# A change to a kernel

A Trainium2 kernel in Tile. Each change is traced through the code before it is run; then its result is given, and at the end why.

## The inputs

From the reference program:

~~~python
D_MODEL = 1024
BATCH = 1
SEQ = 1024
DEPTH = 1
GRID_W = 64
CTX_LEN = 256
NA_HEADS = 8
NA_DH = 64
NA_W = NA_HEADS * NA_DH
NA_KH = 8
NA_KW = 16
GDN_HEADS = 4
GDN_DK = 128
GDN_DV = 128
GDN_W = GDN_HEADS * GDN_DV
GDN_QKV_W = 2 * GDN_HEADS * GDN_DK + GDN_W
GDN_CHUNK = 64
CONV_K = 5
ROPE_AXIS_DIM = GDN_DK // 2
ROPE_BASE = 10000.0
EPS = 1e-6
MIX_W = NA_W + GDN_W
IN_WIDTHS = (NA_W, NA_W, NA_W, NA_W, GDN_QKV_W, GDN_W, 2 * GDN_HEADS, 2 * GDN_HEADS)
IN_DIM = sum(IN_WIDTHS)
IN_SPLITS = tuple(int(s) for s in np.cumsum(IN_WIDTHS)[:-1])
kernel_name = 'hybrid_natten_gdn_diffusion_block'
_drawn_inputs = setup_inputs
def setup_inputs(seed: int = 0) -> dict:
    key = jax.random.key(seed)
    ks = jax.random.split(key, 16)
    f32 = jnp.float32
    nrm = lambda kk, shape, s: jax.random.normal(kk, shape, f32) * s
    x = nrm(ks[0], (BATCH, SEQ, D_MODEL), 1.0)
    c = nrm(ks[1], (BATCH, D_MODEL), 1.0)
    ctx = nrm(ks[2], (BATCH, CTX_LEN, D_MODEL), 1.0)
    c_ctx = nrm(ks[3], (D_MODEL,), 1.0)
    w_ada = nrm(ks[4], (DEPTH, D_MODEL, 3 * D_MODEL), 0.5 * D_MODEL ** -0.5)
    b_ada = nrm(ks[5], (DEPTH, 3 * D_MODEL), 0.01)
    g_pre = 1.0 + nrm(ks[6], (DEPTH, D_MODEL), 0.02)
    g_post = 1.0 + nrm(ks[7], (DEPTH, D_MODEL), 0.02)
    w_in = nrm(ks[8], (DEPTH, D_MODEL, IN_DIM), D_MODEL ** -0.5)
    conv_w = nrm(ks[9], (DEPTH, CONV_K, GDN_QKV_W), CONV_K ** -0.5)
    rpb = nrm(ks[10], (DEPTH, NA_HEADS, 2 * NA_KH - 1, 2 * NA_KW - 1), 0.1)
    A_log = jnp.log(jax.random.uniform(ks[11], (DEPTH, 2, GDN_HEADS), f32, 1.0, 16.0))
    dt = jnp.exp(jax.random.uniform(ks[12], (DEPTH, 2, GDN_HEADS), f32,
                                    math.log(1e-3), math.log(1e-1)))
    dt_bias = dt + jnp.log(-jnp.expm1(-dt))
    gdn_norm_w = 1.0 + nrm(ks[13], (DEPTH, GDN_DV), 0.02)
    w_out = nrm(ks[14], (DEPTH, MIX_W, D_MODEL), MIX_W ** -0.5)
    return {'x': x, 'c': c, 'ctx': ctx, 'c_ctx': c_ctx, 'w_ada': w_ada, 'b_ada': b_ada,
            'g_pre': g_pre, 'g_post': g_post, 'w_in': w_in, 'conv_w': conv_w, 'rpb': rpb,
            'A_log': A_log, 'dt_bias': dt_bias, 'gdn_norm_w': gdn_norm_w, 'w_out': w_out}
def setup_inputs(seed=0):
    import zlib
    import numpy as np
    out = dict(_drawn_inputs(seed))
    spreads = {}
    factors = {'b_ada': 4.821, 'g_pre': 6.551, 'g_post': 8.0, 'rpb': 8.0, 'gdn_norm_w': 8.0}
    for name, (base, spread) in spreads.items():
        noise = np.random.default_rng([zlib.crc32(name.encode()), seed]).standard_normal(out[name].shape)
        drawn = base * np.exp(spread * noise) if base else spread * noise
        out[name] = jnp.asarray(drawn.astype(out[name].dtype))
    for name, factor in factors.items():
        out[name] = (out[name] * factor).astype(out[name].dtype)
    return out
~~~

## The kernel

This version passes the check below. Parts that the changes do not touch are left out, as marked.

~~~python
import math
from contextlib import ExitStack
import ml_dtypes
import numpy as np
import concourse.bass as bass
import concourse.tile as tile
from concourse import mybir
from concourse._compat import with_exitstack
F32 = mybir.dt.float32
F32R = mybir.dt.float32r
I32 = mybir.dt.int32
AF = mybir.ActivationFunctionType
ALU = mybir.AluOpType
AX = mybir.AxisListType
PSUM = bass.MemoryType.PSUM
DRAM = bass.MemoryType.DRAM
P = 128
D = 1024
S = 1024
CT = 256
KC = 8
EPS = 1e-6
NEG = -1.0e30
NCOLS = (24, 32, 32, 24)
KCOL0 = (0, 8, 24, 40)
GCOL0 = (8, 0, 0, 0)
CTYPE = (0, 1, 1, 2)
GW = 497
RPB_FRONT = 136
RPB_LEN = 136 + 3720 + 136
SKEW = RPB_LEN + 240
def host_consts():
# ... lines 33 to 36 left out
    masks = []
    a = np.arange(P) // 16
    c = np.arange(P) % 16
    for rt in range(2):
# ... lines 41 to 44 left out
        for ct in (0, 1, 3):
# ... lines 46 to 59 left out
    cr, sr, cc, sc = (f(z.astype(np.float64)).astype(np.float32)
                      for z, f in ((ar, np.cos), (ar, np.sin), (ac, np.cos), (ac, np.sin)))
# ... lines 62 to 65 left out
    return {
        "c128": np.ascontiguousarray(c128),
        "masks": np.concatenate(masks, axis=1).astype(ml_dtypes.bfloat16),
        "rope": np.ascontiguousarray(np.stack([rc, rs], axis=1)),
    }
MOFF = {}
# ... lines 72 to 76 left out
MTOT = _o
# ... lines 78 to 97 left out
def bc(ap, shape):
    return ap.to_broadcast(shape)
W_ORDER = [3, 0, 1, 2, 4, 5, 6, 7]
M_TAGS = {3: ("k", "v"), 7: ("kt", "kt")}
class K:
    def __init__(self, tc, I, out, dbg=None):
        self.tc, self.nc, self.I, self.out = tc, tc.nc, I, out
        self.dbg = dbg or {}
        self.gate = None
    def load(self, dst, src):
        r = self.nc.sync.dma_start(dst, src)
        self.last_load = r.ins.name
        if self.gate:
            self.tc.add_manual_dep(r.ins, self.gate, mybir.DependencyInfo(mybir.DependencyClass.NoSync,
                                   mybir.DependencyReason.DATA), reason="order of loads")
    def dump(self, name, ap):
        if name in self.dbg:
            self.nc.sync.dma_start(self.dbg[name], ap)
    def rsqrt(self, pool, x, n, tag):
        nc = self.nc
        y = pool.tile([P, n], F32, name=f"rq_y_{tag}", tag=f"rq_y{n}")
        t = pool.tile([P, n], F32, name=f"rq_t_{tag}", tag=f"rq_t{n}")
        nc.vector.tensor_scalar(t.bitcast(I32), x.bitcast(I32), 1, None, ALU.logical_shift_right)
        nc.vector.tensor_scalar(y.bitcast(I32), t.bitcast(I32), -1.0, float(0x5F3759DF), ALU.mult, ALU.add)
        for _ in range(3):
            nc.vector.tensor_tensor(t, y, y, ALU.mult)
            nc.vector.scalar_tensor_tensor(t, t, -0.5, x, ALU.mult, ALU.mult)
            nc.vector.scalar_tensor_tensor(y, t, 1.5, y, ALU.add, ALU.mult)
        return y
    def setup(self, ctx):
        tc, nc, I = self.tc, self.nc, self.I
        self.cp = ctx.enter_context(tc.tile_pool(name="cp", bufs=1, side="left"))
        self.dp = ctx.enter_context(tc.tile_pool(name="dp", bufs=1, space=DRAM))
        cp = self.cp
        c128 = cp.tile([P, 3 * P + 2], F32, name="c128")
# ... lines 133 to 137 left out
        self.cols = cp.tile([P, 117], F32, name="cols")
        self.gg_dram = self.dp.tile([1, D], F32, name="gg_dram")
        self.nwh = cp.tile([P, 1], F32, name="nwh")
        self.ones = cp.tile([P, 1], F32, name="ones")
        nc.gpsimd.memset(self.ones, 1.0)
    def phase0(self):
        tc, nc, I = self.tc, self.nc, self.I
        cp = self.cp
        self.hh = self.hp.tile([P, KC, S], F32R, name="hh")
        self.hl = self.hp.tile([P, KC, S], F32R, name="hl")
        self.chh = self.hp.tile([P, KC, CT], F32R, name="chh")
        self.chl = self.hp.tile([P, KC, CT], F32R, name="chl")
        np_, vp, ps = self.np, self.vp, self.ps
        self.v_dram = self.dp.tile([4, 64, 4, 512], F32, name="v_dram")
        self.gates = np_.tile([P, 10, 16], F32, name="gates")
        self.vcx = np_.tile([P, 2, 512], F32, name="vcx")
        with tc.tile_pool(name="p0", bufs=1, side="right", reuse_waits="tile") as p0:
            vt = p0.tile([P, P], F32, name="vt")
            nc.sync.dma_start(vt[:117], I["vecs"])
            pv = ps.tile([P, 512], F32, name="pv", tag="ta", bufs=3)
# ... lines 158 to 161 left out
            th = p0.tile([P, 16], F32, name="th")
            sc = self.sc = self.np.tile([P, 8, 32], F32, name="sc")
# ... lines 164 to 168 left out
            ss = p0.tile([P, 10], F32, name="ss")
            raw = p0.tile([P, KC, 512], F32, name="raw")
            xt = {}
            def load_x(t):
                x = p0.tile([P, D], F32, name=f"x{t}", tag="x", bufs=5)
                src = I["cx"][t * P:(t + 1) * P, :] if t < 2 else I["x"][(t - 2) * P:(t - 1) * P, :]
                self.load(x, src)
                sq = p0.tile([P, D], F32, name=f"sq{t}", tag="sq", bufs=1)
                nc.scalar.activation(sq, x, AF.Square, accum_out=ss[:, t:t + 1])
                xt[t] = x
            def norm_group(ts):
                n = len(ts)
                for t in ts:
                    if t not in xt:
                        load_x(t)
                var = p0.tile([P, 4], F32, name=f"var{ts[0]}", tag="var", bufs=2)
                nc.vector.tensor_scalar(var[:, :n], ss[:, ts[0]:ts[0] + n], 1.0 / D, EPS, ALU.mult, ALU.add)
                if n < 4:
                    nc.vector.memset(var[:, n:4], 1.0)
                r = self.rsqrt(p0, var, 4, f"x{ts[0]}")
                for i, t in enumerate(ts):
                    nc.vector.tensor_scalar(xt[t], xt[t], r[:, i:i + 1], None, ALU.mult)
            def turn(ts, k):
                pt = ps.tile([P, 512], F32, name=f"pt{ts[0]}_{k}", tag=("ta", "tb")[k % 2], bufs=3 - k % 2)
                for i, t in enumerate(ts):
                    nc.tensor.transpose(pt[:, i * P:(i + 1) * P], xt[t][:, k * P:(k + 1) * P], self.ident)
                return pt
            def modulate(src, hi, lo, k, w):
                m = hi.shape[-1]
                rw = raw[:, k, :m]
                nc.vector.tensor_scalar(rw, src, am[:, k, w:w + 1], ab[k // 4][:, 0, k % 4, w:w + 1],
                                        ALU.mult, ALU.add)
                nc.scalar.copy(hi, rw)
                eng = nc.gpsimd if k % 2 else nc.vector
                eng.tensor_tensor(lo, rw, hi.bitcast(F32), ALU.subtract)
# ... lines 204 to 207 left out
            am = p0.tile([P, 8, 2], F32, name="am")
            ab = []
            for hf in range(2):
                par = [ps.tile([P, 512], F32, name=f"par{hf}{n}", tag="pj", bufs=3) for n in range(2)]
                for k2 in range(4):
                    wt = p0.tile([P, 2, 2, 512], F32, name=f"wada{hf}{k2}", tag="wada", bufs=3)
# ... lines 214 to 224 left out
                rows = p0.tile([P, 2, 512], F32, name=f"rows{hf}", tag="rows", bufs=1)
                nc.vector.tensor_copy(rows[:, 0, :], par[0])
                nc.scalar.copy(rows[:, 1, :], par[1])
                pa = ps.tile([P, 512], F32, name=f"pa{hf}", tag="pj", bufs=3)[:, :16].rearrange(
# ... lines 229 to 232 left out
                abh = p0.tile([P, 2, 4, 2], F32, name=f"ab{hf}")
# ... lines 234 to 258 left out
        self.g_dram = self.dp.tile([P, SKEW], F32, name="g_dram")
        gd = self.g_dram[:, :]
# ... lines 261 to 263 left out
        self.gate = None
    def res_gate(self, cv, ps, q):
        nc, I = self.nc, self.I
        n = 256 * q
        st = lambda nm: self.wp.tile([P, 512], F32, name=nm, tag="st", bufs=4)
        acc = cv.tile([P, 256], F32, name=f"gacc{q}", tag="gacc", bufs=1)
# ... lines 270 to 284 left out
        pg = ps.tile([P, 512], F32, name=f"pg{q}", tag="ta", bufs=3)
# ... lines 286 to 289 left out
    def load_w(self, pool, c0, n, tag, bufs=(3, 4, 4), halves=2, load=None):
# ... lines 291 to 293 left out
        for kh in range(halves):
            wt = lambda c, dt, nb: pool.tile([P, 528], dt, name=f"w{c}_{tag}_{kh}", tag=f"w{c}", bufs=nb)[
# ... lines 296 to 309 left out
    def mm_chan(self, ps, w, hh, hl, t0, n, perm=False):
        nc = self.nc
        his, los = w
        for k in range(KC):
            wh, wl = his[k], los[k]
            xh, xl = hh[:, k, t0:t0 + n], hl[:, k, t0:t0 + n]
            if perm:
                xh, xl = (v.rearrange("p (a t c) -> p t a c", a=8, t=4) for v in (xh, xl))
            nc.tensor.matmul(ps, wh, xh, start=(k == 0), stop=False)
            nc.tensor.matmul(ps, wh, xl, start=False, stop=False)
            nc.tensor.matmul(ps, wl, xh, start=False, stop=(k == KC - 1))
    def mm_tok(self, ps, w, c0, n, xsel):
        nc = self.nc
        his, los = w
        for k in range(KC):
            wh, wl = his[k][:, c0:c0 + n], los[k][:, c0:c0 + n]
            xh, xl = xsel(k)
            nc.tensor.matmul(ps, xh, wh, start=(k == 0), stop=False)
            nc.tensor.matmul(ps, xl, wh, start=False, stop=False)
            nc.tensor.matmul(ps, xh, wl, start=False, stop=(k == KC - 1))
    def nat_tok(self, t):
        return lambda k: (self.hh[:, k, t * P:(t + 1) * P], self.hl[:, k, t * P:(t + 1) * P])
    def ctx_tok(self, t):
        return lambda k: (self.chh[:, k, t * P:(t + 1) * P], self.chl[:, k, t * P:(t + 1) * P])
    def values(self, pool, w, n, tiles):
        nc = self.nc
        m = 264 if n == 0 else 248
        for t in tiles:
            sel = self.nat_tok(t - 2) if t >= 2 else self.ctx_tok(t)
            pv = self.ps.tile([P, 512], F32, name=f"pv{t}_{n}", tag="pj", bufs=3)
            self.mm_tok(pv[:, :264], w, 0, 264, sel)
            if t >= 2:
                vt = self.wp.tile([P, 512], F32, name=f"vt{t}_{n}", tag="st", bufs=4)
                nc.scalar.copy(vt[:, :m], pv[:, :m])
                r = (t - 2) % 2 * 2
                nc.sync.dma_start(self.v_dram[(t - 2) // 2, :, r:r + 2, 264 * n:264 * n + m].rearrange("c r d -> r c d"),
                                  vt[:, :m])
            else:
                nc.scalar.copy(self.vcx[:, t, 264 * n:264 * n + m], pv[:, :m])
            if n:
                nc.vector.tensor_copy(self.gates[:, t, :], pv[:, 248:264])
    def na_proj(self, ap, ps):
        nc = self.nc
        def emit(nm, src, scale, c0):
            n = src.shape[-1]
            hi = self.wp.tile([P, 512], F32R, name=f"sh_{nm}", tag="st", bufs=4)[:, :n]
            lo = self.wp.tile([P, 512], F32R, name=f"sl_{nm}", tag="st", bufs=4)[:, :n]
            nc.scalar.activation(hi, src, AF.Copy, scale=scale)
            nc.vector.scalar_tensor_tensor(lo, src, scale, hi.bitcast(F32), ALU.mult, ALU.subtract)
            nc.sync.dma_start(self.qkh_dram[rows, c0:c0 + n], hi.bitcast(F32))
            nc.sync.dma_start(self.qkl_dram[rows, c0:c0 + n], lo.bitcast(F32))
        for p in range(4):
            rows = slice(P * p, P * p + P)
            w = self.load_w(self.wp, P * p, P, f"nq{p}")
            for gr in range(2):
                pq = ps.tile([P, 512], F32, name=f"pq{p}_{gr}", tag="pj", bufs=3)
# ... lines 366 to 370 left out
            for gr in (2, 0, 1):
                n = 512 if gr < 2 else 256
                pk = ps.tile([P, 512], F32, name=f"pk{p}_{gr}", tag="pj", bufs=3)
# ... lines 374 to 380 left out
    def gate_proj(self, ap, ps, j, c0):
        nc = self.nc
        w = self.load_w(self.wp, c0, P, f"gz{j}")
        for gr in range(2):
            pz = ps.tile([P, 512], F32, name=f"pz{j}_{gr}", tag="pj", bufs=3)
            self.mm_chan(pz, w, self.hh, self.hl, 512 * gr, 512)
            z = self.wp.tile([P, 512], F32, name=f"st_z{j}{gr}", tag="st", bufs=4)
            nc.scalar.activation(z, pz, AF.Tanh, scale=0.5)
            nc.vector.scalar_tensor_tensor(z, z, 1.0, pz, ALU.add, ALU.mult)
            nc.sync.dma_start(self.z_dram[P * j:P * j + P, 512 * gr:512 * gr + 512], z)
            yield
    def na_load(self, na, p):
        nc = self.nc
        if p % 2 == 0:
            na = self.pf
        qhd, qld = self.qkh_dram[:, :], self.qkl_dram[:, :]
        kl = na.tile([P, S + CT], F32, name=f"kl{p}", tag="kl")
        self.load(kl, qld[P * p:P * p + P, S:])
        qk = []
        for hh in range(2):
            r0 = P * p + 64 * hh
            H, L = (slice(0, 64), slice(64, 128)) if hh == 0 else (slice(64, 128), slice(0, 64))
            qs = na.tile([P, S], F32, name=f"qs{p}_{hh}", tag=f"qs{hh}")
            kh = na.tile([P, S + CT], F32, name=f"kh{p}_{hh}", tag=f"kh{hh}")
            self.load(qs[H], qhd[r0:r0 + 64, :S])
            self.load(qs[L], qld[r0:r0 + 64, :S])
            self.load(kh, bass.AP(qhd.tensor, qhd.offset + r0 * (2 * S + CT) + S,
                                          [[0, 2], [2 * S + CT, 64], [1, S + CT]]))
            qk.append(tuple(tuple(v.bitcast(F32R) for v in pr) for pr in ((qs, kh), (qs[H], kl[H]))))
        return qk
    def na_attn(self, na, ps):
        nc = self.nc
        mk = na.tile([P, MTOT], mybir.dt.bfloat16, name="mk")
        self.load(mk, self.I["masks"])
        gd = self.g_dram[:, :]
        vd = self.v_dram.rearrange("n c r d -> (c r) n d")
        def load(p):
            qk = self.na_qk.pop(p) if p in self.na_qk else self.na_load(na, p)
            gts = []
            for hh in range(2):
                gt = na.tile([P, GW], F32, name=f"gt{p}_{hh}", tag="gt", bufs=3)
                base = RPB_FRONT + (2 * p + hh) * 465 + 3 * 31 + 7
                self.load(gt, bass.AP(gd.tensor, gd.offset + base, [[SKEW, P], [1, GW]]))
                gts.append(gt)
            vv = na.tile([P, 4, 4, P], F32, name=f"vv{p}", tag="vv", bufs=2)
            for ct in range(4):
                c0, n = 4 * KCOL0[ct], 4 * NCOLS[ct]
                self.load(vv[:n, ct], vd[c0:c0 + n, :, P * p:P * p + P])
            zs = na.tile([P, S], F32, name=f"zs{p}", tag="zs", bufs=1)
            self.load(zs, self.z_dram[P * p:P * p + P, :])
            return qk, gts, vv, zs
        nxt = load(0)
        for p in range(4):
            qk, gts, vv, zs = nxt
            for rt in range(2):
                sums = na.tile([P, 4, 2, 2], F32, name=f"sums{p}_{rt}", tag="sums", bufs=2)
                po = ps.tile([P, 4, P], F32, name=f"po{p}_{rt}", tag="po", bufs=1)
                for ct in range(4):
                    self.na_unit(na, ps, p, rt, ct, qk, vv, gts, mk, sums, po)
                    if p < 3 and (rt, ct) == (0, 1):
                        self.gate = self.scan_loads if p == 0 else None
                        nxt = load(p + 1)
                        self.gate = None
                    yield
                zv = zs[:, 512 * rt:512 * rt + 512].rearrange("p (a t c) -> p a t c", a=8, t=4)
                nc.vector.tensor_tensor(zv, po.rearrange("p t (a c) -> p a t c", a=8), zv, ALU.mult)
                rs = na.tile([P, 8], F32, name=f"rs{p}_{rt}", tag="rs", bufs=2)
                nc.vector.tensor_tensor(rs.rearrange("p (a b) -> p a b", a=4), sums[:, :, :, 0], sums[:, :, :, 1],
                                        ALU.add)
                nc.vector.tensor_scalar(rs, rs, 2.0, None, ALU.mult)
                nc.vector.reciprocal(rs, rs)
                rb = na.tile([P, 8, 64], F32, name=f"rb{p}_{rt}", tag="rb", bufs=1)
                nc.gpsimd.tensor_copy(rb, bc(rs.unsqueeze(2), [P, 8, 64]))
                pt = ps.tile([P, 512], F32, name=f"prt{p}_{rt}", tag="sl", bufs=2)
                for ct in range(4):
                    nc.tensor.transpose(pt[:, ct * P:(ct + 1) * P],
                                        rb[:, 2 * ct:2 * ct + 2, :].rearrange("p a b -> p (a b)"), self.ident)
                nc.vector.tensor_tensor(zv, pt.rearrange("p (t a c) -> p a t c", t=4, a=8), zv, ALU.mult)
            if p < 3:
                self.load(self.m_dram[P * p:P * p + P, :], zs)
            else:
                self.split_m(3, zs)
            if p == 2:
                self.w_out_early(self.pf, [("kl", 10), ("qs0", 8), ("qs1", 8), ("kh0", 10), ("kh1", 10)])
                self.w_out_early(self.g3, [("o", 8)])
    def w_out_early(self, pool, tags):
        for tag, n in tags:
            w = pool.tile([P, n, P], F32, name=f"wo_{tag}{len(self.wos)}", tag=tag, bufs=1 if pool is self.pf else 2).rearrange(
                "p t c -> p (t c)")
            for o in range(0, n * P - D + 1, D):
                self.wos.append(w[:, o:o + D])
                if len(self.wos) % 2 == 0:
                    self.split_w(W_ORDER[len(self.wos) // 2 - 1], *self.wos[-2:])
    def split_w(self, k, hi, lo):
        nc = self.nc
        hr, lr = hi.bitcast(F32R), lo.bitcast(F32R)
        for o in range(0, D, 512):
            raw = self.g3.tile([P, 512], F32, name=f"wor{k}_{o}", tag="wor", bufs=2)
            nc.sync.dma_start(raw, self.I["w_out"][k * P:(k + 1) * P, o:o + 512])
            nc.scalar.copy(hr[:, o:o + 512], raw)
            nc.gpsimd.tensor_tensor(lr[:, o:o + 512], raw, hi[:, o:o + 512], ALU.subtract)
        self.wo[k] = (hr, lr)
    def split_m(self, k, z):
        nc = self.nc
        hi, lo = (self.g3.tile([P, 10, P], F32, name=f"m{c}{k}", tag=tag, bufs=2).rearrange("p t c -> p (t c)")[
            :, :D] for c, tag in zip("hl", M_TAGS[k]))
        nc.scalar.copy(hi.bitcast(F32R), z)
        nc.vector.tensor_tensor(lo.bitcast(F32R), z, hi, ALU.subtract)
        self.ms[k] = (hi.bitcast(F32R), lo.bitcast(F32R))
    def na_unit(self, na, ps, p, rt, ct, qk, vv, gts, mk, sums, po):
        nc = self.nc
        u = 4 * rt + ct
        nco = NCOLS[ct]
        n, m = 12 * nco, 4 * nco
        mo = MOFF[(rt, CTYPE[ct])]
        tls, tcs = [], []
        for hh in range(2):
            gt = gts[hh]
            gv = bass.AP(gt.tensor, gt[:, (4 * (1 - rt)) * 31 + GCOL0[ct]:].offset,
                         [list(gt.ap[0]), [4 * 31, 3], [1, nco], [31, 4]])
            gm = na.tile([P, 384], F32, name=f"gm{p}_{u}_{hh}", tag="gm", bufs=2)
            nc.gpsimd.tensor_tensor(gm[:, :n].rearrange("p (n c r) -> p n c r", c=nco, r=4), gv,
                                    mk[:, mo:mo + n].rearrange("p (n c r) -> p n c r", c=nco, r=4), ALU.add)
            pcb = ps.tile([P, 512], F32, name=f"pc{p}_{u}_{hh}", tag="sc", bufs=2)
            pl = ps.tile([P, 512], F32, name=f"pl{p}_{u}_{hh}", tag="sl", bufs=2)
            pc = pcb[:, :256]
            pl3 = pl[:, :n].rearrange("p (n c r) -> p n c r", c=nco, r=4)
            for i, (a, b) in enumerate(qk[hh]):
                nc.tensor.matmul(pc, a[:, u * P:(u + 1) * P], b[:, S:S + CT], start=(i == 0), stop=(i == 1))
            for i, (a, b) in enumerate(qk[hh]):
                bv = b[:, 256 * rt:256 * rt + 768].rearrange("p (n r c) -> p n c r", c=64, r=4)[
                    :, :, KCOL0[ct]:KCOL0[ct] + nco, :]
                nc.tensor.matmul(pl3, a[:, u * P:(u + 1) * P], bv, start=(i == 0), stop=(i == 1))
            mi = na.tile([P, 1], F32, name=f"mi{p}_{u}_{hh}", tag="mi", bufs=4)
            nm = na.tile([P, 1], F32, name=f"nm{p}_{u}_{hh}", tag="nm", bufs=4)
            pt = na.tile([P, 640], F32, name=f"pt{p}_{u}_{hh}", tag="pt", bufs=3)
            nc.vector.tensor_reduce(mi, pc, AX.X, ALU.max, negate=True)
            nc.vector.tensor_tensor_reduce(pt[:, :n], pl[:, :n], gm[:, :n], -1.0, mi, ALU.add, ALU.min, nm)
            nc.scalar.activation(pt[:, :n], pt[:, :n], AF.Exp, bias=nm, scale=-1.0, accum_out=sums[:, ct, hh, 0:1])
            nc.scalar.activation(pt[:, 384:640], pc, AF.Exp, bias=nm, accum_out=sums[:, ct, hh, 1:2])
            for rc in range(3):
                nc.tensor.transpose(pl[:m, rc * P:(rc + 1) * P], pt[:, rc * m:(rc + 1) * m], self.ident)
            tl = na.tile([P, 384], F32, name=f"tl{p}_{u}_{hh}", tag="tl", bufs=4)
            nc.vector.tensor_copy(tl[:m, :], pl[:m, :384])
            tls.append(tl)
            for cc in range(2):
                nc.tensor.transpose(pc[:, cc * P:(cc + 1) * P], pt[:, 384 + cc * P:384 + (cc + 1) * P], self.ident)
            tcx = na.tile([P, 2, P], F32, name=f"tcx{p}_{u}_{hh}", tag="tcx", bufs=4)
            nc.scalar.copy(tcx.rearrange("p c q -> p (c q)"), pc)
            tcs.append(tcx)
        for rc in range(3):
            for hh in range(2):
                hb = 64 * hh
                nc.tensor.matmul(po[hb:hb + 64, ct, :], vv[:m, ct, rt + rc, hb:hb + 64], tls[hh][:m, rc * P:(rc + 1) * P],
                                 start=(rc == 0), stop=False, tile_position=(0, hb))
        for cc in range(2):
            for hh in range(2):
                hb = 64 * hh
                nc.tensor.matmul(po[hb:hb + 64, ct, :], self.vcx[:, cc, P * p + hb:P * p + hb + 64], tcs[hh][:, cc, :],
                                 start=False, stop=(cc == 1), tile_position=(0, hb))
    def phase2(self):
        tc, nc, I = self.tc, self.nc, self.I
        ps = self.ps
        with tc.tile_pool(name="cv", bufs=1, side="right", reuse_waits="tile") as cv:
            rope = cv.tile([P, 2, 8, 64], F32, name="rope")
            nc.sync.dma_start(rope, I["rope"])
            done = None
            for h in range(4):
# ... lines 549 to 557 left out
                for t0 in (0, 2, 6):
                    n = 2 if t0 == 0 else 4
                    pt = ps.tile([P, 4, P], F32, name=f"vtp{h}_{t0}", tag="tb", bufs=2)
# ... lines 561 to 563 left out
                    vs = cv.tile([P, 4, P], F32, name=f"vs{h}_{t0}", tag="tok", bufs=3)
# ... lines 565 to 571 left out
    def conv(self, cv, ps, chunk, tag, has_ctx):
        nc = self.nc
        w = self.load_w(self.wp, 2048 + P * chunk, P, f"g{tag}")
        xp = cv.tile([P, 1286], F32, name=f"xp_{tag}", tag="xp", bufs=2)
        acc = cv.tile([P, 1282], F32, name=f"acc_{tag}", tag="acc", bufs=5)
# ... lines 577 to 581 left out
        if has_ctx:
            pc = ps.tile([P, 512], F32, name=f"gpc_{tag}", tag="pj", bufs=3)
            self.mm_chan(pc[:, :CT], w, self.chh, self.chl, 0, CT)
            nc.scalar.copy(xp[:, 2:258], pc[:, :CT])
        for gr in range(2):
            pl = ps.tile([P, 512], F32, name=f"gpl_{tag}{gr}", tag="pj", bufs=3)
# ... lines 588 to 598 left out
    def col(t):
        return t * P if t < 2 else t * P + 2
    def qk_tok(self, cv, ps, h, qa, ka, rope):
        nc, col = self.nc, self.col
        kq = cv.tile([P, 18, P], F32, name=f"kq{h}", tag="kq", bufs=2)
        for which, acc in ((1, qa), (0, ka)):
            groups = ((2, 4), (6, 4)) if which else ((0, 2), (2, 4), (6, 4))
            first, m = groups[0][0], 10 - 2 * which
            ss = cv.tile([P, m], F32, name=f"ss{h}{which}", tag=f"ss{which}", bufs=2)
            pts = []
            for t0, n in groups:
                pt = ps.tile([P, 4, P], F32, name=f"tp{h}_{which}_{t0}", tag="ta", bufs=3)
                for t in range(t0, t0 + n):
                    nc.tensor.transpose(pt[:, t - t0, :], acc[:, col(t):col(t) + P], self.ident)
                for t in range(n):
                    sq = cv.tile([P, P], F32, name=f"sq{h}_{which}{t0 + t}", tag="sq", bufs=1)
# ... lines 615 to 621 left out
            for (t0, n), pt in zip(groups, pts):
                tok = cv.tile([P, 4, P], F32, name=f"tok{h}_{which}_{t0}", tag="tok", bufs=3)
                nc.vector.tensor_tensor(tok[:, :n, :], pt[:, :n, :],
                                        bc(r[:, t0 - first:t0 - first + n].unsqueeze(2), [P, n, P]), ALU.mult)
                if t0:
                    rot = cv.tile([P, 4, P], F32, name=f"rot{h}_{which}{t0}", tag="sr", bufs=2)
# ... lines 628 to 636 left out
                pb = ps.tile([P, 4, P], F32, name=f"tb{h}_{which}_{t0}", tag="tb", bufs=2)
# ... lines 638 to 645 left out
    def gate_prep(self, vp, ps):
        tc, nc, I = self.tc, self.nc, self.I
        gt = self.gates
        T = lambda nm, pool=vp: pool.tile([P, 4, 2, 10], F32, name=nm)
        cp = self.cp
        gv = lambda lo: gt[:, :, lo:lo + 8].rearrange("p t (d h) -> p h d t", d=2)
        sm = vp.tile([P, 2, 4, 2], F32, name="sm")
# ... lines 653 to 677 left out
        ea = vp.tile([P, 4, 2], F32, name="ea")
        nc.scalar.activation(ea, sm[:, 0], AF.Exp)
        nc.vector.scalar_tensor_tensor(v8(g), v8(y), -1.0, b8(ea), ALU.mult, ALU.mult)
        pg = ps.tile([P, 512], F32, name="pgc", tag="ta", bufs=3)
# ... lines 682 to 694 left out
        pgt = ps.tile([P, 512], F32, name="pgt", tag="ta", bufs=3)
        nc.tensor.transpose(pgt[:80, :P], fl(gc), self.ident)
        gct = vp.tile([80, P], F32, name="gct")
        nc.vector.tensor_copy(gct, pgt[:80, :P])
        self.gc_dram = self.dp.tile([80, P], F32, name="gc_dram")
        nc.sync.dma_start(self.gc_dram, gct)
    def delta_front(self, g3, ps, h, kq):
        nc = self.nc
        gcd = self.gc_dram[:, :]
        for t0 in range(0, 10, 2):
            em = g3.tile([P, 2, 2, P], F32, name=f"em{h}_{t0}", tag="em", bufs=2)
            nc.sync.dma_start(em, bass.AP(gcd.tensor, gcd.offset + (20 * h + t0) * P, [[0, P], [10 * P, 2], [1, 2 * P]]))
            if t0:
                eq = g3.tile([P, 2, 2, P], F32, name=f"eq{h}_{t0}", tag="eq", bufs=2)
# ... lines 709 to 716 left out
            pk = ps.tile([P, 2, 2, P], F32, name=f"pk{h}_{t0}", tag="ta", bufs=3)
# ... lines 718 to 723 left out
            pm = g3.tile([P, 2, 2, P], F32, name=f"pm{h}_{t0}", tag="pm", bufs=2)
            qe = g3.tile([P, 2, 2, P], F32, name=f"qe{h}_{t0}", tag="qe", bufs=2) if t0 else None
# ... lines 726 to 736 left out
    def inv_load(self, g3, h):
        nc = self.nc
        ab = g3.tile([80, 32, 32], F32, name=f"ab{h}", tag="ab", bufs=2)
        pd = self.pm_dram[h][:, :, :, :]
        for d in range(2):
            for b in range(4):
                r0 = 40 * d + 10 * b
                nc.sync.dma_start(ab[r0:r0 + 10], bass.AP(pd.tensor, pd.offset + 32 * b * 20 * P + d * 10 * P + 32 * b,
                                                          [[P, 10], [20 * P, 32], [1, 32]]))
        return ab
    def inv_blocks(self, g3, hs, abs_):
# ... lines 748 to 750 left out
        for h in hs:
            vb = g3.tile([80, 32, 32], F32, name=f"vb{h}", tag="vb", bufs=2)
# ... lines 753 to 756 left out
            tbs.append(g3.tile([80, 256], F32, name=f"tb{h}", tag="tb", bufs=2))
# ... lines 758 to 769 left out
        for h, vb in zip(hs, vbs):
            yd = self.dp.tile([80, 32, 32], F32, name=f"yd{h}")
# ... lines 772 to 774 left out
    def inv_merge(self, g3, ps, h, yd):
        nc = self.nc
        pm = g3.tile([P, 2, 10, P], F32, name=f"pmf{h}", tag="pm", bufs=1)
        nc.sync.dma_start(pm, self.pm_dram[h])
        vd = g3.tile([P, 2, 10, 32], F32, name=f"vd{h}", tag="vd", bufs=1)
        ld = g3.tile([P, 2, 10, 32], F32, name=f"ld{h}", tag="ld", bufs=1)
# ... lines 781 to 784 left out
        tm = g3.tile([P, 2, 10, P], F32, name=f"tm{h}", tag="tm", bufs=1)
        xo = g3.tile([P, 10, 64], F32, name=f"xo{h}", tag="xo", bufs=1)
# ... lines 787 to 796 left out
        zt = g3.tile([P, 2, 10, 32], F32, name=f"zt{h}", tag="zt", bufs=1)
        for d in range(2):
            pz = ps.tile([P, 10, 32], F32, name=f"tz{h}_{d}", tag="ta", bufs=3)
# ... lines 800 to 808 left out
        for d in range(2):
            for b in (0, 2):
                s1, s2 = slice(32 * b, 32 * b + 32), slice(32 * b + 32, 32 * b + 64)
                up = d == 0 or b == 2
                lo = d == 1 or b == 0
                if up:
                    pu = ps.tile([P, 10, 32], F32, name=f"tu{h}_{d}{b}", tag="tb", bufs=2)
                    for t in range(10):
                        nc.tensor.matmul(pu[s1, t, :], zt[s2, d, t, :], vd[s2, d, t, :], start=True, stop=True,
                                         tile_position=(32 * b + 32, 32 * b))
                    dst = tm[s1, 0, :, s2] if d == 0 else xo[s1, :, 32:64]
                    nc.vector.tensor_scalar(dst, pu[s1], -1.0, None, ALU.mult)
                if lo:
                    pl = ps.tile([P, 10, 32], F32, name=f"tl{h}_{d}{b}", tag="tb", bufs=2)
                    for t in range(10):
                        nc.tensor.matmul(pl[s2, t, :], vd[s2, d, t, :], zt[s2, d, t, :], start=True, stop=True,
                                         tile_position=(32 * b + 32, 32 * b + 32))
                    dst = tm[s2, 1, :, s1] if d == 1 else xo[s2, :, 0:32]
                    nc.vector.tensor_scalar(dst, pl[s2], -1.0, None, ALU.mult)
        yield
        z2 = g3.tile([P, 2, 10, 64], F32, name=f"z2{h}", tag="z2", bufs=1)
        A, B = slice(0, 64), slice(64, 128)
        parts = [(d, t0, 5) for t0 in (0, 5) for d in range(2)]
        for d, t0, n in parts:
            pz = ps.tile([P, 8, 64], F32, name=f"tz2{h}_{d}{t0}", tag="ta", bufs=3)
            for t in range(n):
                lo = xo[A, t0 + t, :] if d == 0 else tm[A, 1, t0 + t, A]
                nc.tensor.matmul(pz[B, t, :], pm[A, d, t0 + t, B], lo, start=True, stop=True, tile_position=(0, 64))
            nc.scalar.copy(z2[B, d, t0:t0 + n], pz[B, :n])
        yield
        for d, t0, n in parts:
            pu = ps.tile([P, 8, 64], F32, name=f"tu2{h}_{d}{t0}", tag="tb", bufs=2)
            for t in range(n):
                if d == 0:
                    nc.tensor.matmul(pu[A, t, :], z2[B, d, t0 + t, :], tm[B, 0, t0 + t, B], start=True, stop=True,
                                     tile_position=(64, 0))
                else:
                    nc.tensor.matmul(pu[B, t, :], xo[B, t0 + t, :], z2[B, d, t0 + t, :], start=True, stop=True,
                                     tile_position=(64, 64))
            if d == 0:
                nc.vector.tensor_scalar(tm[A, 0, t0:t0 + n, B], pu[A, :n], -1.0, None, ALU.mult)
            else:
                nc.vector.tensor_scalar(tm[B, 1, t0:t0 + n, A], pu[B, :n], -1.0, None, ALU.mult)
        yield
        nc.sync.dma_start(self.tm_dram[h], tm)
    def delta_scan(self, g3, ps, h):
        nc = self.nc
        tl = lambda nm, n, b: g3.tile([P, n, P], F32, name=f"{nm}{h}", tag=nm, bufs=b)
        k, v, kt_, tm, qe, eq = tl("k", 10, 2), tl("v", 10, 2), tl("kt", 10, 2), tl("tm", 20, 2), tl("qe", 16, 1), tl("eq", 16, 1)
        if h == 0:
            for c in "hl":
                self.wos.append(g3.tile([P, D], F32, name=f"w{c}7"))
        if h == 2:
            self.split_w(W_ORDER[0], *self.wos)
        for dst, src in ((k, self.k_dram[h]), (v, self.vt_dram[h]), (tm, self.tm_dram[h]), (kt_, self.kt_dram[h]),
                         (qe, self.qe_dram[h]), (eq, self.eq_dram[h])):
            r = nc.sync.dma_start(dst, src)
        if h == 0:
            self.scan_loads = r.ins.name
        if h == 3:
            self.w_out_early(g3, [("tm", 20)])
        tm, qe, eq = (w.rearrange("p (d t) c -> p d t c", d=2) for w in (tm, qe, eq))
        o = g3.tile([P, 8, P], F32, name=f"o{h}", tag="o", bufs=2)
        order = [list(range(10)), [1, 0] + list(range(9, 1, -1))]
        seen = set()
        st = [None, None]
        chain = [ps.tile([P, 512], F32, name=f"pa{h}_{d}", tag=f"pa{d}", bufs=1)[:, :P] for d in range(2)]
        for i in range(10):
            for d in range(2):
# ... lines 878 to 880 left out
                if i < 9:
                    kd = g3.tile([P, P], F32, name=f"kd{nm}", tag="kdt", bufs=3)
                    nc.scalar.activation(kd, kt_[:, t, :], AF.Copy, scale=self.kd[:, h, d, t:t + 1])
                if d == 1:
                    vb = g3.tile([P, P], F32, name=f"vb{nm}", tag="vbt", bufs=2)
# ... lines 886 to 888 left out
                if i:
                    y = g3.tile([P, P], F32, name=f"y{nm}", tag="yt", bufs=3)
# ... lines 891 to 894 left out
                vn = g3.tile([P, P], F32, name=f"vn{nm}", tag="vnt", bufs=4)
                nc.tensor.matmul(pa, tm[:, d, t, :], y, start=True, stop=True)
                if d == 0:
                    nc.scalar.activation(vn, pa, AF.Copy, scale=self.beta[:, h, 0, t:t + 1])
                else:
                    nc.scalar.copy(vn, pa)
                if i < 9:
                    nc.tensor.matmul(pa, kd, vn, start=True, stop=True)
                    sn = g3.tile([P, P], F32, name=f"s{nm}", tag=f"st{d}", bufs=3)
# ... lines 904 to 908 left out
                if t >= 2:
                    po = ps.tile([P, 4, P], F32, name=f"po{nm}", tag="os", bufs=1)
                    nc.tensor.matmul(po[:, 0, :], eq[:, d, t - 2, :], st[d], start=True, stop=False)
                    nc.tensor.matmul(po[:, 0, :], qe[:, d, t - 2, :], vn, start=False, stop=True)
                    ot = o[:, t - 2, :]
                    if t not in seen:
                        nc.scalar.copy(ot, po[:, 0, :])
                        seen.add(t)
                    else:
                        nc.vector.tensor_tensor(ot, po[:, 0, :], ot, ALU.add)
                if i < 9:
                    st[d] = sn
            yield
        self.dump(f"o{h}", o)
        zg = g3.tile([P, S], F32, name=f"zg{h}", tag="zg", bufs=1)
        nc.sync.dma_start(zg, self.z_dram[512 + P * h:512 + P * h + P, :])
        sq = g3.tile([P, P], F32, name=f"osq{h}", tag="osq", bufs=1)
        var = g3.tile([P, 8], F32, name=f"ovar{h}", tag="ovar", bufs=2)
# ... lines 927 to 931 left out
        for gr in range(2):
            pt = ps.tile([P, 4, P], F32, name=f"ot{h}_{gr}", tag="os", bufs=1)
            for t in range(4):
                nc.tensor.transpose(pt[:, t, :], o[:, 4 * gr + t, :], self.ident)
            z = zg[:, 512 * gr:512 * gr + 512]
            nc.vector.scalar_tensor_tensor(z, pt.rearrange("p t c -> p (t c)"), self.nwh, z, ALU.mult, ALU.mult)
        if h < 3:
            nc.sync.dma_start(self.m_dram[512 + h * P:512 + (h + 1) * P, :], zg)
        else:
            self.split_m(7, zg)
        yield
    def phase4(self, p4, ps, last):
        nc, I = self.nc, self.I
        g3 = self.g3
        tl = lambda c, k: p4.tile([P, D], F32, name=f"{c}{k}")
        gt = lambda tag, n: g3.tile([P, n, P], F32, name=f"fin{tag}", tag=tag, bufs=2).rearrange("p t c -> p (t c)")
        tm = gt("tm", 20)
        late = dict(zip(W_ORDER[5:], ((tm[:, :D], tm[:, D:2 * D]), (gt("k", 10)[:, :D], gt("v", 10)[:, :D]),
                                      (tl("wh", 7), tl("wl", 7)))))
        for k in W_ORDER:
            if k not in self.ms and k != 7:
                raw = p4.tile([P, D], F32, name=f"mr{k}", tag="raw", bufs=3)
# ... lines 954 to 960 left out
        ggb = p4.tile([P, D], F32, name="ggb")
        gd = self.gg_dram[:, :]
        nc.sync.dma_start(ggb, bass.AP(gd.tensor, gd.offset, [[0, P], [1, D]]))
        banks = {"sc": 2, "sl": 2, "po": 1, "pa0": 1, "pa1": 1, "os": 1}
        tags = [tag for tag, n in banks.items() for _ in range(n)]
        xs = []
        def products(py, t, n, ks):
            tt, nn = slice(t * P, (t + 1) * P), slice(512 * n, 512 * n + 512)
            for k in ks:
                (mh, ml), (wh, wl) = self.ms[k], self.wo[k]
                nc.tensor.matmul(py, mh[:, tt], wh[:, nn], start=(k == W_ORDER[0]), stop=False)
                nc.tensor.matmul(py, ml[:, tt], wh[:, nn], start=False, stop=False)
                nc.tensor.matmul(py, mh[:, tt], wl[:, nn], start=False, stop=(k == W_ORDER[-1]))
        for tg in range(0, 8, 4):
            tns = [(t, n) for t in range(tg, tg + 4) for n in range(2)]
            pys = {}
            new = lambda tn, tag: pys.update({tn: ps.tile([P, 512], F32, name=f"py{tn[0]}_{tn[1]}", tag=tag,
                                                          bufs=banks[tag])})
            rest = W_ORDER
            if tg == 0:
                for tn, tag in zip(tns[:7], tags):
                    new(tn, tag)
                for i, k in enumerate(W_ORDER[:6]):
                    if i == 3:
                        for _ in last:
# ... lines 986 to 989 left out
                rest = W_ORDER[6:]
                xs = [g3.tile([P, 16, P], F32, name=f"fin{c}", tag=c, bufs=1).rearrange("p t c -> p (t c)")
                      for c in ("qe", "eq")]
            else:
                for tn, tag in zip(tns, tags):
                    new(tn, tag)
            for tn in tns:
                products(pys[tn], *tn, W_ORDER if tn == (3, 1) else rest)
                t, n = tn
                if n:
                    self.out_tile(p4, t, [pys[t, n] for n in range(2)], ggb,
                                  *(x[:, D * (t % 2):D * (t % 2) + D] for x in xs))
    def out_tile(self, p4, t, py, ggb, x, y):
        nc, I = self.nc, self.I
        nc.sync.dma_start(x, I["x"][t * P:(t + 1) * P, :])
        ss = p4.tile([P, 2], F32, name=f"yss{t}", tag="yss", bufs=2)
        for n in range(2):
            nc.scalar.activation(y[:, 512 * n:512 * n + 512], py[n], AF.Square, accum_out=ss[:, n:n + 1])
        var = p4.tile([P, 1], F32, name=f"yv{t}", tag="yv", bufs=2)
        nc.vector.tensor_tensor(var, ss[:, 0:1], ss[:, 1:2], ALU.add)
        nc.vector.tensor_scalar(var, var, 1.0 / D, EPS, ALU.mult, ALU.add)
        r = self.rsqrt(p4, var, 1, f"y{t}")
        for n in range(2):
            nn = slice(512 * n, 512 * n + 512)
            nc.vector.scalar_tensor_tensor(y[:, nn], py[n], r, ggb[:, nn], ALU.mult, ALU.mult)
        nc.gpsimd.tensor_tensor(y, y, x, ALU.add)
        nc.sync.dma_start(self.out[t * P:(t + 1) * P, :], y)
    def phase_a2(self):
        tc, ps = self.tc, self.ps
        with tc.tile_pool(name="a2", bufs=1, side="right", reuse_waits="tile") as ap:
            def projections():
                for h in (2, 3):
                    yield from self.gate_proj(ap, ps, 4 + h, 3584 + P * h)
                pr = self.na_proj(ap, ps)
                for _ in range(5):
                    yield next(pr)
                w = self.load_w(self.wp, [(1024, 264)], 264, "nv0", halves=4)
                for t in range(2, 12, 2):
                    self.values(ap, w, 0, [t % 10, t % 10 + 1])
                    yield
                self.na_qk = {0: self.na_load(self.pf, 0)}
                yield from pr
            yds = {}
            def blocks():
                for hs in ((0, 1), (2, 3)):
                    abs_ = [self.inv_load(ap, h) for h in hs]
                    yield
                    ys = yield from self.inv_blocks(ap, hs, abs_)
                    yds.update(zip(hs, ys))
                    yield
            def merges():
                for h in range(4):
                    while h not in yds:
                        yield
                    yield from self.inv_merge(ap, ps, h, yds[h])
                    yield
# ... lines 1046 to 1049 left out
            for _ in pr:
                for i, (g, r) in enumerate(zip(gens, (3, 3))):
                    credit[i] += r
                    while credit[i] > 0:
# ... lines 1054 to 1058 left out
    def phase_b(self):
        tc = self.tc
        g3 = self.g3
        self.wos, self.wo, self.ms = [], {}, {}
        def scans(ps):
            for h in range(4):
                yield from self.delta_scan(g3, ps, h)
        with tc.tile_pool(name="bs", bufs=1, space=PSUM, reuse_waits="tile") as ps:
            sc = scans(ps)
            done = 0
            with tc.tile_pool(name="na", bufs=1, side="right", reuse_waits="tile") as na:
                for u, _ in enumerate(self.na_attn(na, ps)):
                    while done < min(43, (u + 1) * 1.38):
                        next(sc)
                        done += 1
            with tc.tile_pool(name="p4", bufs=1, side="right", reuse_waits="tile") as p4:
                self.phase4(p4, ps, sc)
    def run(self):
        tc = self.tc
        with ExitStack() as ctx:
            self.setup(ctx)
            dt = lambda nm, shape: self.dp.tile(shape, F32, name=nm)
# ... lines 1081 to 1087 left out
            self.qkh_dram, self.qkl_dram = (self.dp.tile([512, S + S + CT], F32, name=f"qk{c}_dram") for c in "hl")
            self.z_dram = dt("z_dram", [D, S])
            self.m_dram = dt("m_dram", [D, S])
            with tc.tile_pool(name="np", bufs=1, side="right", reuse_waits="tile") as self.np, ExitStack() as fx:
                with tc.tile_pool(name="wp", bufs=1, side="left", reuse_waits="tile") as self.wp, \
                     tc.tile_pool(name="hp", bufs=1, side="left", reuse_waits="tile") as self.hp, \
                     tc.tile_pool(name="as", bufs=1, space=PSUM, reuse_waits="tile") as self.ps:
                    with tc.tile_pool(name="vp", bufs=1, side="right", reuse_waits="tile") as self.vp:
                        self.phase0()
                    self.phase2()
                    self.pf = fx.enter_context(tc.tile_pool(name="pf", bufs=1, side="right", reuse_waits="tile"))
                    self.phase_a2()
                with tc.tile_pool(name="g3", bufs=1, side="left", reuse_waits="tile") as self.g3:
                    self.phase_b()
@with_exitstack
def hybrid_kernel(ctx, tc, I, out, dbg=None):
    K(tc, I, out, dbg).run()
def kernel(**inputs):
    import concourse.bacc as bacc
    from concourse.bass_utils import run_bass_kernel_spmd
    nc = bacc.Bacc("TRN2", target_bir_lowering=False, num_devices=1)
    arrays = layout_inputs(inputs)
    I = {k: nc.dram_tensor(f"in_{k}", v.shape, mybir.dt.from_np(v.dtype), kind="ExternalInput").ap()
         for k, v in arrays.items()}
    out = nc.dram_tensor("out_y", (S, D), F32, kind="ExternalOutput").ap()
    with tile.TileContext(nc, schedule_with_timeline_sim=True) as tc:
        hybrid_kernel(tc, I, out)
    r = run_bass_kernel_spmd(nc, [{f"in_{k}": v for k, v in arrays.items()}], core_ids=[0])
    return r.results[0]["out_y"].reshape(1, S, D)
~~~

## The check

Each version is built for the chip and then run in the instruction-level simulator with its race detector on. The run must end, and the outputs must be finite and agree with the reference within bounds. A version can fail by a data race, a semaphore race, a deadlock, NaN or inf, wrong values, a read of memory that it has not written, or a refusal by the build. The simulator fills memory that was never written with NaN and refuses most reads of bytes that still belong to an earlier tile. Tile gives a tile its slot at its first write; tiles of one tag take their slots in the order in which the code first writes them, while other ready work may be reordered; a deadlock over slots is found when the kernel is built.

## Change 1, to the kernel above

~~~diff
--- before.py
+++ after.py
@@ -103,6 +103,7 @@
     def __init__(self, tc, I, out, dbg=None):
         self.tc, self.nc, self.I, self.out = tc, tc.nc, I, out
         self.dbg = dbg or {}
+        self.na_first = None
         self.gate = None
     def load(self, dst, src):
         r = self.nc.sync.dma_start(dst, src)
@@ -410,8 +411,6 @@
         return qk
     def na_attn(self, na, ps):
         nc = self.nc
-        mk = na.tile([P, MTOT], mybir.dt.bfloat16, name="mk")
-        self.load(mk, self.I["masks"])
         gd = self.g_dram[:, :]
         vd = self.v_dram.rearrange("n c r d -> (c r) n d")
         def load(p):
@@ -426,6 +425,7 @@
             for ct in range(4):
                 c0, n = 4 * KCOL0[ct], 4 * NCOLS[ct]
                 self.load(vv[:n, ct], vd[c0:c0 + n, :, P * p:P * p + P])
+            self.na_first = self.na_first or self.last_load
             zs = na.tile([P, S], F32, name=f"zs{p}", tag="zs", bufs=1)
             self.load(zs, self.z_dram[P * p:P * p + P, :])
             return qk, gts, vv, zs
@@ -436,7 +436,7 @@
                 sums = na.tile([P, 4, 2, 2], F32, name=f"sums{p}_{rt}", tag="sums", bufs=2)
                 po = ps.tile([P, 4, P], F32, name=f"po{p}_{rt}", tag="po", bufs=1)
                 for ct in range(4):
-                    self.na_unit(na, ps, p, rt, ct, qk, vv, gts, mk, sums, po)
+                    self.na_unit(na, ps, p, rt, ct, qk, vv, gts, self.mk, sums, po)
                     if p < 3 and (rt, ct) == (0, 1):
                         self.gate = self.scan_loads if p == 0 else None
                         nxt = load(p + 1)
@@ -860,11 +860,14 @@
                 self.wos.append(g3.tile([P, D], F32, name=f"w{c}7"))
         if h == 2:
             self.split_w(W_ORDER[0], *self.wos)
-        for dst, src in ((k, self.k_dram[h]), (v, self.vt_dram[h]), (tm, self.tm_dram[h]), (kt_, self.kt_dram[h]),
-                         (qe, self.qe_dram[h]), (eq, self.eq_dram[h])):
-            r = nc.sync.dma_start(dst, src)
+        for i, (dst, src) in enumerate(((k, self.k_dram[h]), (v, self.vt_dram[h]), (tm, self.tm_dram[h]),
+                                        (kt_, self.kt_dram[h]), (qe, self.qe_dram[h]), (eq, self.eq_dram[h]))):
+            if h or i >= 3:
+                self.gate = self.na_first
+            self.load(dst, src)
+        self.gate = None
         if h == 0:
-            self.scan_loads = r.ins.name
+            self.scan_loads = self.last_load
         if h == 3:
             self.w_out_early(g3, [("tm", 20)])
         tm, qe, eq = (w.rearrange("p (d t) c -> p d t c", d=2) for w in (tm, qe, eq))
@@ -958,9 +961,6 @@
                 self.ms[k] = (mh, ml)
             if k not in self.wo:
                 self.split_w(k, *late[k])
-        ggb = p4.tile([P, D], F32, name="ggb")
-        gd = self.gg_dram[:, :]
-        nc.sync.dma_start(ggb, bass.AP(gd.tensor, gd.offset, [[0, P], [1, D]]))
         banks = {"sc": 2, "sl": 2, "po": 1, "pa0": 1, "pa1": 1, "os": 1}
         tags = [tag for tag, n in banks.items() for _ in range(n)]
         xs = []
@@ -987,6 +987,9 @@
                     for tn in tns[:7]:
                         products(pys[tn], *tn, [k])
                 new(tns[7], "os")
+                ggb = g3.tile([P, D], F32, name="ggb", tag="zg", bufs=1)
+                gd = self.gg_dram[:, :]
+                nc.sync.dma_start(ggb, bass.AP(gd.tensor, gd.offset, [[0, P], [1, D]]))
                 rest = W_ORDER[6:]
                 xs = [g3.tile([P, 16, P], F32, name=f"fin{c}", tag=c, bufs=1).rearrange("p t c -> p (t c)")
                       for c in ("qe", "eq")]
@@ -1027,6 +1030,8 @@
                 for t in range(2, 12, 2):
                     self.values(ap, w, 0, [t % 10, t % 10 + 1])
                     yield
+                self.mk = self.pf.tile([P, MTOT], mybir.dt.bfloat16, name="mk")
+                self.load(self.mk, self.I["masks"])
                 self.na_qk = {0: self.na_load(self.pf, 0)}
                 yield from pr
             yds = {}
~~~

### Trace

1. Hunks in order.
 - `__init__`: new `self.na_first = None`.
 - `na_attn`: the `mk` tile and its load leave pool `na`.
 - `load(p)`: records `self.na_first` after the four `vv` loads.
 - `na_unit` call: operand `mk` becomes `self.mk`.
 - `delta_scan`: six loads go through `self.load`, some with `self.gate = self.na_first`; `self.scan_loads` is taken from `self.last_load`.
 - `phase4`: `ggb` leaves `p4`, and is made in `g3` under tag `zg`, bufs=1, after the first block of products.
 - `phase_a2`: `self.mk` is made in `pf` and loaded before `na_load(self.pf, 0)`.

2. Is `na_first` a real name when `delta_scan` first uses it? `phase_b` iterates `self.na_attn(na, ps)` first. Its first trip runs `nxt = load(0)`, which ends the `vv` loop with ct=3 and runs `self.na_first = self.na_first or self.last_load`. `last_load` is the name of that DMA. Then `na_unit` runs and yields u=0. Only now does `done < min(43, 1.38)` let `next(sc)` run, at done=0 and done=1. So h=0 finds a name. The `or` keeps that first name for p=1,2,3.

3. Does the gate state leak between the two generators? For h=0, i=0,1,2 `self.gate` is left as it is. It is None then, since `load(0)` ran ungated and `run` passes phase0's `self.gate = None`. From i=3, and for all six loads of h=1..3, the gate is set. `self.gate = None` follows the loop, and no `yield` lies inside it. In `na_attn`, the gate is set, `load(p + 1)` runs, and the gate is cleared, also without a yield. Neither can see the other's value.

4. Can the new ordering edges close a cycle? Edges: kt, qe, eq of h=0 come after the `vv` ct=3 load of p=0. The loads of p=1, made at u=1 before its yield, come after `scan_loads`, which is now `self.last_load` after the loop, the eq load of h=0, the same DMA that `r.ins.name` was. That assignment happened after u=0, so it exists at u=1. The chain is vv(p0), then eq(h0), then p1 loads. `na_first` is ungated, and depends on `v_dram` and on the space below `na`, which is earlier code. For h=1 to 3 the edge also points back to vv(p0). Every edge goes backward in code order, and both ends are SP DMAs, so NoSync only orders one queue. No cycle is formed.

5. Do these ordering-only edges replace a wait that data needs? Destination and source of each load are unchanged, for example `k` from `self.k_dram[h]`; Tile tracks those accesses and emits their semaphores. The edge adds order only. The Trainium skill's DMA page says that two DMAs on one queue are not ordered by completion, but no data passes between `vv` and `kt`, so nothing rests on it.

6. Who writes `self.mk` before `na_unit` reads it? `projections` sets it after the five `values` trips and loads it from `I["masks"]`; `phase_a2` precedes `phase_b` in `run`. The existing `self.na_qk` is set in the same place and is already used by `load(0)`, so the generator reaches this point. The reader is `nc.gpsimd.tensor_tensor(gm..., gv, mk[...], ALU.add)`, with operands in SBUF, fp32 and bf16 as before. GpSimd's ban on PSUM is not touched.

7. Does the tile live long enough? `self.pf` is entered on `fx`, which closes with the `np` block, after `phase_b`. `w_out_early(self.pf, ...)` takes tags kl, qs0, qs1, kh0, kh1 only; none is `mk`, so its slot is never handed on during the units of p=3.

8. Space in `phase_a2`, where `pf` grows. The offsets' loop is left out. If it lays out 12*nco for column types 24, 32, 24 and both rt, MTOT is 2*(288+384+288)=1920, or 3840 bytes. The sums per partition:
 - `hp` 32768*2+8192*2=81920.
 - `wp` 11*2112+4*2048=31424, with load_w's default buffers.
 - `np` 640+4096+1024=5760.
 - `pf` 5120+4096*2+5120*2+3840=27392.
 - printed `a2` tiles: ab 8192, vb 8192, tb 2048, pmf 10240, vd, ld, xo, zt 4*2560, tm 10240, z2 5120, giving 54272.
 - printed `cp` about 2020.

 Total 202788 of the skill's about 208 KiB, leaving about 10,000. Left-out tiles of `cp` draw on this; the gate tables of `gate_prep` are of size 4*2*10*4=320 bytes each. Is the margin consistent? `phase_b` keeps `pf` plus `na`, so moving 3840 bytes between them leaves its total unchanged. The printed lines show room, though the full total cannot be formed.

9. `ggb` under tag `zg`: shape [P, D] is [128, 1024] fp32, the same 4096 bytes as `zg` [P, S]. With one buffer, the first write must wait for `zg3` to be released. Order in code: `delta_scan(3)` writes zg3, multiplies it by the transposed outputs, and `split_m(7, zg)` reads it in a ScalarE copy and a VectorE subtract. That generator is consumed by `for _ in last:` at i == 3, before `ggb`. The loop's body and the lines after it are partly left out; the next printed line `new(tns[7], "os")` follows them.

10. Could `ggb` waiting on zg3 starve something zg3 needs? zg3's last readers write the two `kt` slots in `split_m`. Those slots come from kt2 and kt3, whose readers are the `kd` activations of the scans. None of these waits on `ggb`. The zg3 load is an SP DMA earlier in the code, and tiles of a tag are first written in code order. The SP DMAs behind `ggb`, the x loads and output stores in `out_tile`, are later needs. So a wait at that DMA cannot close on itself.

11. Is `ggb` written before every read, and still defined for tg=4? It is assigned under `if tg == 0`, before the loop `for tn in tns` that calls `out_tile(..., ggb, ...)`. Python keeps the local for tg=4, and no further `zg` tile is made. Its source `self.gg_dram` is the same broadcast access pattern, `[[0, P], [1, D]]`, with the partitions in dim 0 of the destination. The readers are VectorE `scalar_tensor_tensor` with py in PSUM and ggb in SBUF, so only one tensor input is in PSUM, as the skill's PSUM page requires.

12. Removed block: the old `ggb` load and old `mk` load carried no explicit semaphore or increment. `gd` in `na_attn` is still assigned for the `gt` loads; `gd` in `phase4` moves with `ggb`.

13. Weighing: the riskiest new access is the `ggb` DMA into the single `zg` slot. It is closed by `split_m(7, zg)` being the last user and by `for _ in last:` standing before it. The second risk, space in `phase_a2`, closes with about 10 KB before the left-out small tiles. Gate edges all point backward. The forecast is that the version passes.

Verdict before the run: it passes the check (chance of passing: 88 in 100).

### Result

The version passed the check.

## Why change 1 passed

A near version deadlocked:

~~~text
DeadlockException: Deadlock detected!
Tile zg3_9680 (needed by I-9681, InstDMACopy from kernel.py::927) is waiting for a slot of tag 'zg' of pool 'g3' (bufs=1); all of that tag's slots are held by ggb_9608.
Tile ot3_1_9713 (needed by I-9714, InstMatmult from kernel.py::938) is waiting for a slot of tag 'os' of pool 'bs' (bufs=1); all of that tag's slots are held by ot3_0_9707.
Tile py4_0_9951 (needed by I-9959, InstMatmult from kernel.py::974) is waiting for a slot of tag 'sc' of pool 'bs' (bufs=2); all of that tag's slots are held by py0_0_9610, py0_1_9611.
[cut]
~~~

From that version to this one:

~~~diff
--- before.py
+++ after.py
@@ -962,7 +962,4 @@
             if k not in self.wo:
                 self.split_w(k, *late[k])
-        ggb = g3.tile([P, D], F32, name="ggb", tag="zg", bufs=1)
-        gd = self.gg_dram[:, :]
-        nc.sync.dma_start(ggb, bass.AP(gd.tensor, gd.offset, [[0, P], [1, D]]))
         banks = {"sc": 2, "sl": 2, "po": 1, "pa0": 1, "pa1": 1, "os": 1}
         tags = [tag for tag, n in banks.items() for _ in range(n)]
@@ -991,4 +988,7 @@
                         products(pys[tn], *tn, [k])
                 new(tns[7], "os")
+                ggb = g3.tile([P, D], F32, name="ggb", tag="zg", bufs=1)
+                gd = self.gg_dram[:, :]
+                nc.sync.dma_start(ggb, bass.AP(gd.tensor, gd.offset, [[0, P], [1, D]]))
                 rest = W_ORDER[6:]
                 xs = [g3.tile([P, 16, P], F32, name=f"fin{c}", tag=c, bufs=1).rearrange("p t c -> p (t c)")
~~~

The riskiest spot is `ggb`, now in pool `g3` under tag `zg` with bufs=1, the only slot `zg3` also uses. The rule is Tile's, from the stated checker rules and the message: tiles of one tag are first written in code order, and a slot is freed only after its tile's last accessor.

Here `ggb` is made after `for _ in last:`, which runs the rest of `delta_scan` for h=3. The 43 earlier `next(sc)` calls stop at the yield after i=9, so `zg3` is made inside that loop. Its last reader, `split_m(7, zg)`, needs nothing of `ggb`, so the slot frees.

The near version made `ggb` before that loop. Its message says `zg3_9680` waits on the slot held by `ggb_9608`. `ggb` is freed after the last `out_tile`; every `out_tile` needs products with k=7, hence `self.ms[7]`, which `split_m(7, zg)` makes from `zg3`. That closes the cycle. `ot3_1` waits because `ot3_0` is read by an instruction that also needs `zg3`; `py4_0` waits because `py0_0` and `py0_1` lack k=7.

The kernel before the change gave `ggb` its own tile in `p4`, so order did not matter.

The trace in hindsight. Steps 9 and 10 decided it: `zg3` is written and last read before `ggb`, and nothing `zg3` needs waits on `ggb`. The trace did not spell out the reverse cycle through `self.ms[7]`. Step 8's sums recount to 202788, leaving about 10,000. Its `phase_b` remark covers the `na` stage only; beside `p4`, `mk` adds 3840 bytes and `ggb` takes away 4096, so that stage falls by 256.

Step 8 assumed the left-out offsets loop and could not total the left-out tiles; step 9 met partly left-out lines around `for _ in last:`. The pass settles that the build found space and no slot deadlock. A chip run: not run.

To carry over. When a tile is moved onto a single-buffer tag of another pool, check that its first write stands in the code after the tag's previous tile is made, including one made inside a generator drained later, and that the previous tile's readers need nothing derived from the moved tile.
